# A change to a kernel

A Trainium2 kernel in raw Bass. Each change is traced through the code before it is run; then its result is given, and at the end why.

## The inputs

From the reference program:

~~~python
D_MODEL = 1024
BATCH = 1
SEQ = 128
DEPTH = 1
DEC_BATCH = 1
DEC_SEQ = 512
PAST_LEN = 256
GRID_W = 64
H_Q = 8
H_KV = 2
HD = 128
ROPE_F = HD // 4
ROPE_THETA = 10000.0
Q_BLOCK = 128
D_INNER = 2 * D_MODEL
SSD_P = 64
H_SSD = D_INNER // SSD_P
SSD_G = 8
SSD_N = 128
CONV_K = 5
CHUNK = 128
D_FF = 4 * D_MODEL
ALPHA = (2.0 * DEPTH) ** 0.25
BETA = (8.0 * DEPTH) ** -0.25
EPS = 1e-6
Q_DIM = H_Q * HD
KV_DIM = H_KV * HD
BC_DIM = SSD_G * SSD_N
XBC_DIM = D_INNER + 2 * BC_DIM
DT_DIM = 2 * H_SSD
GATE_DIM = 2 * D_MODEL
IN_DIM = Q_DIM + 2 * KV_DIM + D_INNER + XBC_DIM + DT_DIM + GATE_DIM
SPLIT_IDX = [Q_DIM, Q_DIM + KV_DIM, Q_DIM + 2 * KV_DIM, Q_DIM + 2 * KV_DIM + D_INNER,
             Q_DIM + 2 * KV_DIM + D_INNER + XBC_DIM, Q_DIM + 2 * KV_DIM + D_INNER + XBC_DIM + DT_DIM]
kernel_name = "hybrid_gqa_ssd_diffusion_prefix_step"
~~~

The reference program's inputs, by name, type and shape:

~~~text
x_prompt: float32 [1, 128, 1024]
x_sample: float32 [1, 512, 1024]
cache_k: float32 [1, 1, 256, 2, 128]
cache_v: float32 [1, 1, 256, 2, 128]
state_ssd: float32 [1, 1, 2, 32, 64, 128]
c: float32 [1, 1024]
c_ctx: float32 [1024]
w_mod: float32 [1, 1024, 6144]
b_mod: float32 [1, 6144]
w_in: float32 [1, 1024, 9792]
q_norm: float32 [1, 128]
k_norm: float32 [1, 128]
conv_w: float32 [1, 5, 4096]
conv_b: float32 [1, 4096]
a_log: float32 [1, 2, 32]
dt_bias: float32 [1, 2, 32]
d_skip: float32 [1, 32]
ssd_norm: float32 [1, 2048]
w_attn_o: float32 [1, 1024, 1024]
w_ssd_o: float32 [1, 2048, 1024]
w_out: float32 [1, 1024, 1024]
ln1_g: float32 [1, 1024]
ln1_b: float32 [1, 1024]
w_mlp1: float32 [1, 1024, 4096]
b_mlp1: float32 [1, 4096]
w_mlp2: float32 [1, 4096, 1024]
b_mlp2: float32 [1, 1024]
ln2_g: float32 [1, 1024]
ln2_b: float32 [1, 1024]
~~~

## The kernel

This version passes the check below. Parts that the changes do not touch are left out, as marked.

~~~python
import math
from contextlib import ExitStack, contextmanager
import concourse.bass as bass
from concourse import mybir
F32 = mybir.dt.float32
F32R = mybir.dt.float32r
ACT = mybir.ActivationFunctionType
ALU = mybir.AluOpType
AX = mybir.AxisListType
P = 128
D = 1024
KT = D // P
CTX, LAT, PAST = 128, 512, 256
NT = (CTX + LAT) // P
HQ, HKV, HD = 8, 2, 128
DI = 2 * D
NH, SP_ = 32, 64
NG, NS = 8, 128
R = NH // NG
BC = NG * NS
# ... lines 21 to 23 left out
EPS = 1e-6
SCALE = HD ** -0.5
C_Q = 0
C_Z = HQ * HD + 2 * HKV * HD
C_XBC = C_Z + DI
C_DT = C_XBC + XBC
C_G = C_DT + 2 * NH
TP = CTX + 2 + LAT + 2
HALF = TP // 2
NCONV = CTX + 2 + LAT
BW = 256
K_ID, K_LE, K_GE, K_GT, K_LT, K_ONE, K_COS, K_SIN = (P * n for n in (0, 1, 2, 3, 4, 5, 6, 10))
K_ALL = 14 * P
GRID_W, ROPE_THETA = 64, 10000.0
Q_CONV, Q_CB, Q_SN, Q_B1, Q_BM, Q_C = 0, 160, 192, 208, 240, 288
Q_ALL = 304
def tok(t):
    return 0 if t == 0 else 2 + t * P
def count(sem, step=1, start=0):
    return {"sem": sem, "step": step, "base": start, "k": 0, "round": None, "per": 0}
def value(c, back=0):
    v = c["step"] * (c["base"] + c["k"] - back)
    assert v > 0, "a wait stands where there is something to wait for"
    return v if c["round"] is None else c["round"] * (c["per"] * c["step"]) + v
def step(c, n=1):
    c["k"] += n
    return c["step"]
def due(c, back=0):
    step(c)
    return value(c, back)
def some(c, back=0):
    n = c["base"] + c["k"] - back
    assert c["round"] is None or n > 0, "in a loop every round waits"
    return n > 0
# ... lines 58 to 60 left out
def rounds(eng, n, *counts):
    with eng.Fori(0, n) as i:
        for c, per in counts:
            c["base"], c["k"], c["round"], c["per"] = c["base"] + c["k"], 0, i, per
        yield i
        for c, per in counts:
            assert c["k"] == per, f"{c['sem']}: {c['k']} signals in a round, not {per}"
    for c, per in counts:
        c["base"], c["k"], c["round"] = c["base"] + n * per, 0, None
def build(nc, a, outs):
# ... lines 71 to 85 left out
    with ExitStack() as ctx:
        def sb(n, shape, dt=F32):
            return ctx.enter_context(nc.sbuf_tensor(n, shape, dt))
        def sem(n):
            return ctx.enter_context(nc.semaphore(n))
        raw = sb("raw", [P, 2, KT, BW])
        whi = sb("whi", [P, 2, KT, BW], F32R)
        wlo = sb("wlo", [P, 2, KT, BW], F32R)
        hh = sb("hh", [P, KT, TP], F32R)
        hl = sb("hl", [P, KT, TP], F32R)
        cst = sb("cst", [P, K_ALL])
        colp = sb("colp", [P, Q_ALL])
        siluc = sb("siluc", [P, 2 * KT])
        ssplit = sb("ssplit", [P, KT, 4], F32R)
        modc = sb("modc", [P, 6 * KT, 2])
# ... lines 101 to 105 left out
        mv = sb("mv", [P, NT, 4])
# ... lines 107 to 113 left out
        ident = cst[:, K_ID:K_ID + P]
# ... lines 115 to 127 left out
                                   **{x: y for x, y in zip(names[1:], shape[1:])})
        c0 = Carve()
        xin = c0(NT, D)
# ... lines 131 to 137 stand in the diff
        cvo = c1(2, NCONV)
        cvs = c1(2, NCONV)
        nst = c1(2, NT, P)
# ... lines 141 to 239 left out
        lnr2 = raw[:, 0].rearrange("p (a k) n -> p a (k n)", a=2)
        xq = xo
        acc = ctx.enter_context(nc.psum_tensor("acc", [P, 4, 512], F32))
# ... lines 243 to 250 stand in the diff
            acst_ok acs_out kcr_in kct_out rot_ok
            out_kv zst_out0 zst_out1 gst_out0 gst_out1 qts_out0 qts_out1 score_ready max_ok exp_ok prob_ok
            pv_ready att_hi att_ok att_in av_in
# ... lines 254 to 260 left out
            ff_ok final_ok out_done norm_in g1_in hb_first_out""".split() + [f"mod_in{r}" for r in range(KT)]
        s = {n: ctx.enter_context(nc.semaphore(n)) for n in names}
        OPEN = ("nat_out", "conv_out", "zst_out", "gst_out", "qts_out")
        pair = lambda n: [count(s[n + b], 16, 1 if n in OPEN else 0) for b in "01"]
        W = lambda ap: ap.rearrange("(k p) n -> p k n", p=P)
        w_mod, w_in = W(a["w_mod"][0]), W(a["w_in"][0])
# ... lines 267 to 273 stand in the diff
        U_AO = U_G + 4 * 2 * D // BW
        U_SO = U_AO + KT
        U_OUT = U_SO + KT
# ... lines 277 to 298 left out
                return p // NT if p % NT == NT - 1 else None
            return DI // BW + (p - N_ZP) // 4 if (p - N_ZP) % 4 == 3 else None
        RX, RB, RC = DI // P // 4, BC // P // 4, BC // P // 4
# ... lines 302 to 308 stand in the diff
            sp.dma_start(prow[0:32, 1], cw[P:160]).then_inc(s["rows_in"], 16)
            sp.dma_start(prow[32:64, 1], rows(a["conv_b"])).then_inc(s["rows_in"], 16)
            sp.dma_start(prow[64:80, 1], rows(a["ssd_norm"])).then_inc(s["rows_in"], 16)
            sp.dma_start(prow[80:112, 1], rows(a["b_mlp1"])).then_inc(s["rows_in"], 16)
            sp.dma_start(prow[0:48, 2], rows(a["b_mod"])).then_inc(s["rows_in"], 16)
            sp.dma_start(prow[0:8, 3], a["c_ctx"].rearrange("(c p) -> c p", p=P)).then_inc(s["rows_in"], 16)
# ... lines 315 to 331 stand in the diff
                step(mlo)
            sp.dma_start(wdt, w_in[:, :, C_DT:C_DT + 2 * NH]).then_inc(s["dt_in"], 16)
            sp.dma_start(dtb, a["dt_bias"].rearrange("o a h -> o (a h)")[0].partition_broadcast(P)).then_inc(s["dt_in"], 16)
            sp.dma_start(alg, a["a_log"].rearrange("o a h -> o (a h)")[0].partition_broadcast(P)).then_inc(s["dt_in"], 16)
            with rounds(sp, RX + RB + RC - 1, (raws[0], 1), (raws[1], 1), (mraws[0], 1), (mraws[1], 1),
                        (lo, 2), (mlo, 2)) as i:
# ... lines 338 to 340 left out
                        sp.wait_ge(lo["sem"], value(lo, 2))
                    load(b, w_in[:, :, bass.ds(i * (2 * BW) + (C_XBC + (b + 2) * BW), BW)])
                for b in range(2):
                    step(mlo)
                    sp.wait_ge(mlo["sem"], value(mlo, 2))
                    sp.dma_start(mraw[:, b], w_mod[:, :, bass.ds(i * (2 * BW) + (10 + b) * BW, BW)]).then_inc(mraws[b]["sem"], step(mraws[b]))
# ... lines 347 to 351 left out
                            sp.wait_ge(lo["sem"], value(lo, 2))
# ... lines 353 to 355 left out
                sp.wait_ge(lo["sem"], value(lo, 2))
# ... lines 357 to 359 left out
            sp.dma_start(nrow[:, 0], a["q_norm"][0].partition_broadcast(P)).then_inc(s["norm_in"], 16)
# ... lines 361 to 368 left out
                sp.wait_ge(c["sem"], value(c))
            for c in pair("conv_out"):
                step(c, 2 * 2 * (RB + RC))
                sp.wait_ge(c["sem"], value(c))
# ... lines 373 to 377 left out
                sp.dma_start(flat(bnx[b]), bn_d[c]).then_inc(bnin[b]["sem"], step(bnin[b]))
                sp.dma_start(flat(xs[b]), xs_d[c]).then_inc(xsin[b]["sem"], step(xsin[b]))
# ... lines 380 to 382 left out
                sp.dma_start(ctx_t[b], bct_d[c][:, NG:]).then_inc(ctin[b]["sem"], step(ctin[b]))
# ... lines 384 to 437 left out
                        sp.wait_ge(z["sem"], value(z))
# ... lines 439 to 464 left out
                sp.wait_ge(c["sem"], value(c))
# ... lines 466 to 484 left out
                sp.wait_ge(c["sem"], value(c))
            gat_in = pair("gat_in")
            def gate_in(k):
                sp.dma_start(gat[:, k % 2], g_d[k]).then_inc(gat_in[k % 2]["sem"], step(gat_in[k % 2]))
# ... lines 489 to 502 left out
                    sp.wait_ge(lo["sem"], value(lo, 2))
# ... lines 504 to 511 left out
                sp.wait_ge(c["sem"], value(c))
# ... lines 513 to 520 left out
                        sp.wait_ge(lo["sem"], value(lo, 2))
# ... lines 522 to 533 left out
                    sp.wait_ge(lo["sem"], value(lo, 2))
# ... lines 535 to 539 left out
                        sp.wait_ge(lo["sem"], value(lo, 2))
# ... lines 541 to 544 left out
                        sp.wait_ge(lo["sem"], value(lo, 2))
# ... lines 546 to 549 left out
                        sp.wait_ge(lo["sem"], value(lo, 2))
# ... lines 551 to 557 left out
                    sp.wait_ge(lo["sem"], value(lo, 2))
# ... lines 559 to 562 left out
                    sp.wait_ge(lo["sem"], value(lo, 2))
                load(b % 2, w_2[:, 3 * KT:4 * KT, b * BW:(b + 1) * BW])
            sp.wait_ge(lo["sem"], value(lo, 1))
            sp.dma_start(lnr2[:, 0], a["ln2_g"][0].partition_broadcast(P)).then_inc(s["rows2_in"], 16)
            sp.dma_start(lnr2[:, 1], a["ln2_b"][0].partition_broadcast(P)).then_inc(s["rows2_in"], 16)
            for t in range(NT):
                sp.wait_ge(s["final_ok"], t + 1)
                dst = y_p[0] if t == 0 else y_s[0, (t - 1) * P:t * P]
# ... lines 571 to 573 left out
        def _(po):
# ... lines 575 to 577 left out
            turned, silu = count(s["turned_free"]), count(s["conv_silu"])
            step(turned)
            def store_turned(u, dst):
                po.wait_ge(turned["sem"], due(turned))
                po.dma_start(dst, nst[:, u]).then_inc(nat_out[u]["sem"], step(nat_out[u]))
            def store_conv(u, g):
                po.wait_ge(silu["sem"], due(silu))
                to = bct_d[:, :, g]
                po.dma_start(to[0], cvs[:, u, 0:P]).then_inc(conv_out[u]["sem"], step(conv_out[u]))
                po.dma_start(to[1:NT].rearrange("c p o t -> p c (o t)"),
                                                cvs[:, u, 2 + P:NCONV].rearrange("p (c t) -> p c t", t=P)).then_inc(conv_out[u]["sem"], step(conv_out[u]))
# ... lines 589 to 605 left out
                    po.wait_ge(copied["sem"], due(copied))
                    po.dma_start(qkt_d[h], qts[:, h % 2]).then_inc(qo[h % 2]["sem"], step(qo[h % 2]))
# ... lines 608 to 617 left out
            po.wait_ge(free["sem"], value(free))
# ... lines 619 to 637 left out
                            po.wait_ge(free["sem"], value(free))
                            po.dma_start(z_d.rearrange("t p c -> p t c")[:, part, b * BW:(b + 1) * BW],
                                         zst[:, part]).then_inc(z["sem"], step(z))
# ... lines 641 to 643 left out
                        po.wait_ge(free["sem"], value(free))
                        po.dma_start(g_d[u], gst[:, u % 2]).then_inc(go[u % 2]["sem"], step(go[u % 2]))
# ... lines 646 to 650 left out
            for d, buf in ((0, hF), (1, hB)):
                dst = out_st[0, 0, d].rearrange("(j h) q n -> (h q) j n", h=2)
# ... lines 653 to 673 left out
                po.wait_ge(free["sem"], due(free))
                po.dma_start(m1_d[n], ast[:, n % 2]).then_inc(ao[n % 2]["sem"], step(ao[n % 2]))
            for c in ao:
                po.wait_ge(c["sem"], value(c))
# ... lines 678 to 686 left out
        def _(pe):
            lo, ready, free = count(s["lo_done"]), count(s["acc_ready"]), count(s["acc_free"])
            mlo, mod_used = count(s["mod_lo_done"]), count(s["mod_used"])
            turned, tfree, silu = count(s["turned"]), count(s["turned_free"]), count(s["conv_silu"])
            mcopied = count(s["mod_copied"])
            def mul(out, l, r, first=True, last=True):
                return pe.matmul(out, l, r, start=first, stop=last)
            pe.wait_ge(s["rows_in"], 16 * 9)
            for j, n, q in ((0, P, Q_CONV), (1, 112, P), (2, 48, Q_BM), (3, 16, Q_C)):
                last = pe.transpose(tp[:, 0, q:q + n], prow[0:n, j], ident[0:n, 0:n])
            last.then_inc(s["rows_turned"], 1)
            def mod_block(wh, wl, out):
                for k in range(KT):
                    last_k = k == KT - 1
                    if last_k:
                        mul(out[0:2], ssplit[:, k, 0:2], wl[:, k], False, False)
                    last = mul(out, ssplit[:, k], wh[:, k], k == 0, last_k)
                    if not last_k:
                        mul(out[0:2], ssplit[:, k, 0:2], wl[:, k], False, False)
                return last
            def mod_columns(out, rows, n):
                for j in range(n):
# ... lines 709 to 744 stand in the diff
                    step(free)
                    if some(free, 2):
                        pe.wait_ge(free["sem"], value(free, 2))
                    for k in range(KT):
                        for m, w in ((mh, whi), (mh, wlo), (ml, whi)):
                            last = mul(acc[:, 2 * u, 0:BW], m[:, k, tok(t):tok(t) + P], w[:, slot, k],
                                       k == 0 and w is whi and m is mh, k == KT - 1 and m is ml)
                    last.then_inc(ready["sem"], step(ready))
            def turn_tile(n):
                pe.wait_ge(silu["sem"], due(silu))
                step(tfree)
                if some(tfree, 1):
                    pe.wait_ge(tfree["sem"], value(tfree, 1))
                for t in range(NT):
# ... lines 759 to 769 stand in the diff
                    pe.wait_ge(mlo["sem"], due(mlo))
                    mod_block(mwh[:, b], mwl[:, b], tp[0:4, 2, b * BW:(b + 1) * BW]).then_inc(mod_used["sem"], step(mod_used))
                if turning:
                    turn_tile(3)
                pe.wait_ge(mrows["sem"], due(mrows))
                step(mcopied)
# ... lines 776 to 787 stand in the diff
            pe.wait_ge(s["dt_dve"], 1)
            pe.wait_ge(mcopied["sem"], value(mcopied))
            pe.wait_ge(tfree["sem"], value(tfree))
            for k in range(KT):
                for w, m in ((wdh, hh), (wdh, hl), (wdl, hh)):
# ... lines 793 to 800 left out
                        pe.wait_ge(lo["sem"], due(lo))
                        n_block(b, mh, ml)
            def qkv_block(n):
                pe.wait_ge(lo["sem"], due(lo))
                n_block(n % 2, hh, hl)
            turned, tfree = count(s["qk_turned"]), count(s["qk_copied"])
            def turn_heads(n):
                pe.wait_ge(s["rot_ok"], n + 1)
                step(tfree, 2)
                if some(tfree, 2):
                    pe.wait_ge(tfree["sem"], value(tfree, 2))
                for h in range(2):
                    for t in range(NT):
                        dst = tp[:, 2 * h + 1, 0:P] if t == 0 else tp[:, 2 * h, (t - 1) * P:t * P]
                        last = pe.transpose(dst, rot[:, n % 2, t, h * HD:(h + 1) * HD], ident)
                    last.then_inc(turned["sem"], step(turned))
# ... lines 817 to 843 left out
            pe.wait_ge(tfree["sem"], value(tfree))
# ... lines 845 to 853 left out
            last.then_inc(turned["sem"], step(turned))
            step(tfree)
            pieces = count(s["acc_ready"])
            def z_tile(p):
                slot, t, u = p // NT % 2, p % NT, p % 2
                if t == 0:
                    pe.wait_ge(lo["sem"], due(lo))
                step(free)
                pe.wait_ge(free["sem"], value(free, 2))
# ... lines 863 to 866 left out
                last.then_inc(ready["sem"], step(ready))
            def gate_piece(n):
                unit, half = n // 2, n % 2
                slot, sub = unit // 2 % 2, unit % 2
                if n % 4 == 0:
                    pe.wait_ge(lo["sem"], due(lo))
                step(free)
                pe.wait_ge(free["sem"], value(free, 2))
# ... lines 875 to 879 left out
                last.then_inc(ready["sem"], step(ready))
# ... lines 881 to 892 left out
                pe.wait_ge(btin["sem"], due(btin))
                pe.wait_ge(ctin[b]["sem"], due(ctin[b]))
                if some(qok):
                    pe.wait_ge(qok["sem"], value(qok))
                for g in range(NG):
                    last = mul(tp[:, g // 4, (g % 4) * P:(g % 4 + 1) * P], btx[:, g], ctx_t[b][:, g])
                last.then_inc(cbr["sem"], step(cbr))
# ... lines 900 to 902 left out
                        pe.wait_ge(hbin[q // 2]["sem"], due(hbin[q // 2]))
                    step(car)
                    if some(car, 1):
                        pe.wait_ge(car["sem"], value(car, 1))
                else:
                    if some(stc):
                        pe.wait_ge(stc["sem"], value(stc))
# ... lines 910 to 924 left out
                last.then_inc(quad["sem"], step(quad))
# ... lines 926 to 930 left out
                        pe.wait_ge(xd["sem"], due(xd))
                    states(q, b, sbk, c)
                pe.wait_ge(m_ok["sem"], due(m_ok))
# ... lines 934 to 936 left out
                        pe.wait_ge(qok["sem"], value(qok, 2))
# ... lines 938 to 940 left out
                last.then_inc(grp["sem"], step(grp))
# ... lines 942 to 945 left out
            pe.wait_ge(tfree["sem"], value(tfree))
            products(0)
            pe.wait_ge(bnin[0]["sem"], due(bnin[0]))
# ... lines 949 to 953 left out
            pe.wait_ge(qok["sem"], value(qok))
            pe.wait_ge(stc["sem"], value(stc))
# ... lines 956 to 960 left out
                        pe.wait_ge(h0c["sem"], value(h0c, 2))
# ... lines 962 to 964 left out
                    last.then_inc(h0t["sem"], step(h0t))
# ... lines 966 to 974 left out
                        pe.wait_ge(bnin[j % 2]["sem"], due(bnin[j % 2]))
                    pe.wait_ge(xwo["sem"], due(xwo))
                    step(bfree)
                    if some(bfree, 2):
                        pe.wait_ge(bfree["sem"], value(bfree, 2))
# ... lines 980 to 982 left out
                    last.then_inc(bst["sem"], step(bst))
# ... lines 984 to 986 left out
                    pe.wait_ge(bfree["sem"], value(bfree))
                    pe.wait_ge(h0c["sem"], value(h0c))
                b = (c + 1) % 2
                products(b)
                pe.wait_ge(bnin[b]["sem"], due(bnin[b]))
# ... lines 992 to 995 left out
            pe.wait_ge(free["sem"], value(free))
            pe.wait_ge(qok["sem"], value(qok))
# ... lines 998 to 1007 left out
                        pe.wait_ge(expd["sem"], value(expd, 2))
# ... lines 1009 to 1015 left out
                        pe.wait_ge(expd["sem"], value(expd, 2))
                    for r in range(R):
                        last = mul(acc[:, 2 * u, r * P:(r + 1) * P], qT[:, R * g + r, LAT:], qT[:, HQ + g, LAT:])
                last.then_inc(score["sem"], step(score))
# ... lines 1020 to 1170 left out
        def _(act):
# ... lines 1172 to 1175 left out
            def split_hi(slot):
                act.wait_ge(raws[slot]["sem"], due(raws[slot]))
                act.activation(whi[:, slot], raw[:, slot], ACT.Copy).then_inc(hi["sem"], step(hi))
            var, dev = count(s["var_ok"]), count(s["dev_ok"])
            def roots(ap):
                act.wait_ge(var["sem"], due(var))
                act.activation(ap, ap, ACT.Sqrt).then_inc(dev["sem"], step(dev))
            def out_of_acc(dst, src, func):
                act.wait_ge(ready["sem"], due(ready))
                act.activation(dst, src, func).then_inc(free["sem"], step(free))
            act.wait_ge(s["rows_turned"], 1)
            act.wait_ge(s["turned_free"], 1)
            act.activation(siluc[:], tp[:, 0, Q_C:Q_C + 2 * KT], ACT.Silu).then_inc(steps["sem"], step(steps))
# ... lines 1189 to 1223 stand in the diff
            nat_out, conv_out = pair("nat_out"), pair("conv_out")
            step(tfree)
            def evacuate(n):
                act.wait_ge(padded["sem"], due(padded))
                out_of_acc(xpad[:, n % 2, 2:2 + TP].rearrange("p (a b) -> p a b", a=2),
                           acc[:, 2 * (n % 2):2 * (n % 2) + 2, 0:HALF], ACT.Copy)
            def smooth(n, stored):
# ... lines 1231 to 1234 left out
                act.activation(cvs[:, n % 2], cvo[:, n % 2], ACT.Silu).then_inc(silu["sem"], step(silu))
            def turned_out(n):
                act.wait_ge(turned["sem"], due(turned))
# ... lines 1238 to 1240 left out
                act.activation(nst[:, n % 2, 0], tp[:, 1, 0:P], ACT.Copy)
                act.activation(nst[:, n % 2, 1:NT].rearrange("p t c -> p (t c)"), tp[:, 0], ACT.Copy).then_inc(tfree["sem"], step(tfree))
            mraws = pair("mraw_in")
            def split_mod_hi(b):
                act.wait_ge(mraws[b]["sem"], due(mraws[b]))
# ... lines 1246 to 1252 stand in the diff
                    if n % 2 == 0:
                        split_mod_hi(n // 2)
                    else:
                        split_hi(n // 2)
                    if turning and n:
# ... lines 1258 to 1265 stand in the diff
            padded = count(s["conv_ok"])
# ... lines 1267 to 1273 stand in the diff
                xbc_round(True, False)
            with rounds(act, RB, *every, *turning, *storing):
                xbc_round(True, True)
            with rounds(act, RC, *every, *storing):
                xbc_round(False, True)
            act.wait_ge(s["dt_in"], 48)
            act.activation(wdh[:], wdt, ACT.Copy).then_inc(s["dt_act"], 1)
            act.activation(alg, alg, ACT.Exp).then_inc(steps["sem"], step(steps))
            act.wait_ge(s["dt_pe"], 1)
            act.activation(dtt.rearrange("p (a b) -> p a b", a=2), tp[0:2 * NH, 0:2, 0:HALF], ACT.Copy).then_inc(s["dt_act"], 1)
# ... lines 1284 to 1286 left out
            def heads_out(n):
                for h in range(2):
# ... lines 1289 to 1292 left out
                    act.activation(qts[:, h, 0:LAT], tp[:, 2 * h], ACT.Copy).then_inc(qc["sem"], step(qc))
# ... lines 1294 to 1300 left out
            def decays_in(n):
                c, g = n // NG, n % NG
                src = acs_d[:, c, R * g:R * g + R].rearrange("d r t -> d (r t)").partition_broadcast(P)
# ... lines 1304 to 1434 left out
            def exps(n):
# ... lines 1436 to 1439 left out
                if n < N_SCORE:
                    sc = acc[:, 2 * u:2 * u + 2].rearrange("p a b -> p (a b)")[:, 0:LAT + PAST]
                    act.activation(pr[:, u], sc, ACT.Exp, bias=sm[:, u, 0:1], scale=SCALE,
                                             accum_out=sm[:, u, 4:5]).then_inc(ex["sem"], step(ex))
                else:
                    for r in range(R):
                        last = act.activation(pr[:, u, r * P:(r + 1) * P], acc[:, 2 * u, r * P:(r + 1) * P], ACT.Exp,
                                              bias=sm[:, u, r:r + 1], scale=SCALE, accum_out=sm[:, u, 4 + r:5 + r])
# ... lines 1448 to 1512 left out
            half, msum, mhi = count(s["w_half"]), count(s["merge_sum"]), count(s["merge_hi"])
# ... lines 1514 to 1543 left out
            def modulate(t):
# ... lines 1545 to 1549 left out
                for k in range(ks.stop):
                    last = act.activation(hft[:, t % 2, k], turned_at(t, k), ACT.Identity,
                                          bias=modc[:, 3 * KT + k, m:m + 1], scale=modc[:, 4 * KT + k, m:m + 1])
# ... lines 1553 to 1592 left out
        def _(dve):
# ... lines 1594 to 1596 left out
            def do(ins):
                ins.then_inc(dv["sem"], step(dv))
                dve.wait_ge(dv["sem"], value(dv))
            def split_lo(slot):
                dve.wait_ge(hi["sem"], due(hi))
                dve.tensor_tensor(wlo[:, slot], raw[:, slot], whi[:, slot].bitcast(F32), ALU.subtract).then_inc(lo["sem"], step(lo))
            def over(ap, *shape):
                return ap.unsqueeze(len(ap.shape)).broadcast_to([P, *shape])
# ... lines 1605 to 1607 left out
            dve.wait_ge(s["rows_turned"], 1)
            dve.tensor_copy(colp[:], tp[:, 0, 0:Q_ALL]).then_inc(s["turned_free"], 1)
            dve.wait_ge(s["turned_free"], 1)
            var, dev = count(s["var_ok"]), count(s["dev_ok"])
            def statistics(t, src):
                for j in range(2):
                    last = dve.bn_stats(st6[:, t, j], src[:, j * 512:(j + 1) * 512])
                do(last)
                do(dve.bn_aggr(mv[:, t, 0:2], st6[:, t, 0:2].rearrange("p a b -> p (a b)")))
            def gathered(t):
                do(dve.bn_aggr(mv[:, t, 0:2], st6[:, t].rearrange("p a b -> p (a b)")))
            def deviations():
                dve.tensor_scalar(mv[:, :, 2], mv[:, :, 1], EPS, None, ALU.add).then_inc(var["sem"], step(var))
                inverses()
            def inverses():
                dve.wait_ge(dev["sem"], due(dev))
                do(dve.reciprocal(mv[:, :, 2], mv[:, :, 2]))
                do(dve.scalar_tensor_tensor(mv[:, :, 3], mv[:, :, 0], -1.0, mv[:, :, 2], ALU.mult, ALU.mult))
# ... lines 1626 to 1628 left out
            def normed(t, dst, src):
                return dve.tensor_scalar(dst, src, mv[:, t, 2:3], mv[:, t, 3:4], ALU.mult, ALU.add)
            dve.wait_ge(s["cond_hi"], 1)
            dve.tensor_tensor(ssplit[:, :, 2:4], siluc[:].rearrange("p (c k) -> p k c", k=KT),
                              ssplit[:, :, 0:2].bitcast(F32), ALU.subtract).then_inc(s["cond_lo"], 1)
            mhi, mlo = count(s["mod_hi_done"]), count(s["mod_lo_done"])
# ... lines 1635 to 1672 stand in the diff
                o, x = cvo[:, n % 2], xpad[:, n % 2]
                step(silu)
                if some(silu, 2):
                    dve.wait_ge(silu["sem"], value(silu, 2))
                do(dve.tensor_scalar(o, x[:, 0:NCONV], w(0), colp[:, bass.ds(ct + Q_CB, 1)], ALU.mult, ALU.add))
                for t in range(1, TAPS):
                    ins = dve.scalar_tensor_tensor(o, x[:, t:t + NCONV], w(t), o, ALU.mult, ALU.add)
# ... lines 1680 to 1686 stand in the diff
                    convolve(n, i * 4 + n)
                    if n % 2 == 1:
                        split_lo(n // 2)
                    else:
                        split_mod_lo(mwl[:, n // 2], mraw[:, n // 2], mwh[:, n // 2])
                dve.wait_ge(mcols["sem"], due(mcols))
                dst = modc[:, bass.ds(i * 4 + 2 * KT, 4)]
                bias = colp[:, bass.ds(i * 4 + (Q_BM + 2 * KT), 4)]
                parts = tp[:, 3, 0:16].rearrange("p (b c) -> p b c", c=4)
                do(dve.tensor_tensor(dst, parts[:, :, 0:2], over(bias, 4, 2), ALU.add))
                dve.tensor_tensor(dst, dst, parts[:, :, 2:4], ALU.add).then_inc(cmod["sem"], step(cmod))
            dve.wait_ge(cmod["sem"], value(cmod))
            dve.tensor_scalar(modc[:, 4 * KT:5 * KT], modc[:, 4 * KT:5 * KT], 1.0, None, ALU.add).then_inc(s["modc_ok"], 1)
            dve.wait_ge(s["dt_in"], 48)
            dve.wait_ge(s["dt_act"], 1)
            dve.tensor_tensor(wdl[:], wdt, wdh[:].bitcast(F32), ALU.subtract).then_inc(s["dt_dve"], 1)
# ... lines 1703 to 1706 left out
            def squared(n):
# ... lines 1708 to 1711 left out
                dve.tensor_scalar(msf, msf, 1.0 / HD, EPS, ALU.mult, ALU.add).then_inc(var["sem"], step(var))
                split_lo(n % 2)
            def rotated(n):
# ... lines 1715 to 1733 left out
                dve.tensor_tensor(rot[:, n % 2, 1:NT], q[:, 1:NT], t5[:, 1:NT], ALU.add).then_inc(s["rot_ok"], 1)
# ... lines 1735 to 1740 left out
            squared(0)
            dve.wait_ge(s["dt_act"], 3)
            do(dve.tensor_tensor(dts[:], dtu[:, 2], dtu[:, 1], ALU.add))
# ... lines 1744 to 1750 stand in the diff
            dve.wait_ge(s["dt_act"], 5)
            dve.wait_ge(s["dt_act"], 4)
            dve.tensor_tensor(dta[:], tp[:, 1, 0:NT * 2 * NH].rearrange("p (t h) -> p t h", t=NT), dtu[:, 1], ALU.subtract)
            do(dve.tensor_reduce(kmx, dtu[:, 1], AX.X, ALU.max))
            dve.tensor_tensor(dta[:], dta[:], over(kmx, NT, 2 * NH), ALU.add)
# ... lines 1756 to 1918 left out
            def maxima(n):
                u = n % 2
                dve.wait_ge(score["sem"], due(score))
                if n < N_SCORE:
                    sc = acc[:, 2 * u:2 * u + 2].rearrange("p a b -> p (a b)")[:, 0:LAT + PAST]
                    do(dve.tensor_reduce(sm[:, u, 8:9], sc, AX.X, ALU.max))
                    dve.tensor_scalar(sm[:, u, 0:1], sm[:, u, 8:9], -SCALE, None, ALU.mult).then_inc(mx["sem"], step(mx))
                else:
                    sc = acc[:, 2 * u].rearrange("p (r t) -> p r t", r=R)
# ... lines 1928 to 1939 left out
            def att_lower(h):
                dve.wait_ge(ahi["sem"], due(ahi))
                if h < HQ:
                    cols = (slice(h, h + 1), slice(CTX + 2, NCONV))
                    src = tp[:, 2 + h % 2].unsqueeze(1)
                else:
                    cols = (slice(R * (h - HQ), R * (h - HQ) + R), slice(0, CTX))
                    src = tp[:, 2 + h % 2].rearrange("p (r t) -> p r t", r=R)
# ... lines 1948 to 2010 left out
            gbo, msum, mhi, mok = count(s["gb_ok"]), count(s["merge_sum"]), count(s["merge_hi"]), count(s["merge_ok"])
# ... lines 2012 to 2153 left out
def kernel(**inputs):
# ... lines 2155 to 2165 left out
    consts = np.concatenate([p.astype(np.float32) for p in parts] + [table(cos, cos), table(-sin, sin)], 1).astype(np.float32)
# ... lines 2167 to 2176 left out
~~~

## The check

Each version is built for the chip and then run in the instruction-level simulator with its race detector on. The run must end, and the outputs must be finite and agree with the reference within bounds. A version can fail by a data race, a semaphore race, a deadlock, NaN or inf, wrong values, a read of memory that it has not written, or a refusal by the build. The simulator fills memory that was never written with NaN and refuses most reads of bytes that still belong to an earlier tile.

## Change 1, to the kernel above

~~~diff
--- before.py
+++ after.py
@@ -131,7 +131,6 @@
         prow = c0(4, P)
         hf = c0(2, TP)
         mod0 = c0(KT, KT, BW)
-        mrow0 = mod0[0:4, 0].rearrange("p k n -> p (k n)")
         c1 = Carve()
         mraw = c1(2, KT, BW)
         xpad = c1(2, TP + 2)
@@ -243,8 +242,9 @@
         tp = ctx.enter_context(nc.psum_tensor("tp", [P, 4, 512], F32))
         pair_of = lambda n: (acc if n % 4 < 2 else tp)[:, 2 * (n % 2):2 * (n % 2) + 2]
         turned_at = lambda t, k: (tp[:, 2 * (t % 2) + k // 4] if t < NT - 1 else acc[:, 1 + 2 * (k // 4)])[:, (k % 4) * P:(k % 4 + 1) * P]
-        modp = tp[:, 2, 0:8 * KT].rearrange("p (b c) -> p b c", c=4)
-        names = """rows_in rows_turned x_in xn_ok hi_of_h h_ok modc_ok mod_used mod_hi_done mod_lo_done
+        modp = acc[:, 3, 0:4 * KT].rearrange("p (b c) -> p b c", c=2)
+        x_bank = lambda k: (tp[:, 2 * (k % 2)], tp[:, 2 * (k % 2) + 1, 0:P])
+        names = """rows_in rows_turned x_in xn_ok x_turned x_free0 x_free1 hi_of_h h_ok modc_ok mod_used mod_hi_done mod_lo_done
             mod_rows mod_cols cond_hi cond_lo raw_in0 raw_in1 mraw_in0 mraw_in1 hi_done lo_done w_half
             acc_ready acc_free dve_step act_step conv_ok conv_silu turned turned_free nat_out0 nat_out1
             conv_out0 conv_out1 dt_in dt_dve dt_act dt_pe
@@ -267,7 +267,7 @@
         w_ao, w_so, w_out = W(a["w_attn_o"][0]), W(a["w_ssd_o"][0]), W(a["w_out"][0])
         w_1, w_2 = W(a["w_mlp1"][0]), W(a["w_mlp2"][0])
         block = ctx.enter_context(nc.Block())
-        U_XBC = KT
+        U_XBC = 0
         U_QKV = U_XBC + 2 * XBC // BW
         U_Z = U_QKV + 6 * NT
         U_G = U_Z + DI // BW * NT
@@ -302,7 +302,7 @@
         NKC = PAST // P
         @block.sync
         def _(sp):
-            sp.dma_start(cst[:], a["consts"]).then_inc(s["rows_in"], 16)
+            sp.dma_start(cst[:, 0:K_COS], a["consts"][:, 0:K_COS]).then_inc(s["rows_in"], 16)
             cw = a["conv_w"][0].rearrange("t (c p) -> (t c) p", p=P)
             rows = lambda ap: ap.rearrange("o (c p) -> (o c) p", p=P)
             sp.dma_start(prow[:, 0], cw[0:P]).then_inc(s["rows_in"], 16)
@@ -315,17 +315,20 @@
             sp.dma_start(prow[8:16, 3], rows(a["c"])).then_inc(s["rows_in"], 16)
             raws, mraws = pair("raw_in"), pair("mraw_in")
             lo, mlo = count(s["lo_done"]), count(s["mod_lo_done"])
-            step(mlo, KT)
             def load(slot, src):
                 sp.dma_start(raw[:, slot], src).then_inc(raws[slot]["sem"], step(raws[slot]))
             sp.dma_start(mod0[:, 0], w_mod[:, :, 0:BW]).then_inc(s["mod_in0"], 16)
             sp.dma_start(xin[:, 0], a["x_prompt"][0]).then_inc(s["x_in"], 16)
             sp.dma_start(xin[:, 1:NT], a["x_sample"][0].rearrange("(t p) d -> p t d", p=P)).then_inc(s["x_in"], 16)
-            for r in range(1, KT):
-                sp.dma_start(mod0[:, r], w_mod[:, :, r * BW:(r + 1) * BW]).then_inc(s[f"mod_in{r}"], 16)
-            for b in range(2):
-                load(b, w_in[:, :, C_XBC + b * BW:C_XBC + (b + 1) * BW])
-                step(lo)
+            def mod_in(*rs):
+                for r in rs:
+                    sp.dma_start(mod0[:, r], w_mod[:, :, r * BW:(r + 1) * BW]).then_inc(s[f"mod_in{r}"], 16)
+            mod_in(4, 1, 5)
+            load(0, w_in[:, :, C_XBC:C_XBC + BW])
+            mod_in(2, 6, 3, 7)
+            load(1, w_in[:, :, C_XBC + BW:C_XBC + 2 * BW])
+            step(lo, 2)
+            sp.dma_start(cst[:, K_COS:], a["consts"][:, K_COS:]).then_inc(s["norm_in"], 16)
             sp.wait_ge(s["h_ok"], KT)
             for b in range(2):
                 sp.dma_start(mraw[:, b], w_mod[:, :, (8 + b) * BW:(9 + b) * BW]).then_inc(mraws[b]["sem"], step(mraws[b]))
@@ -709,36 +712,38 @@
                     last = mul(out[:, j], rows[0:4, j * P:(j + 1) * P], ident[0:4, 0:4])
                 return last
             pe.wait_ge(s["cond_lo"], 1)
-            for r in range(KT):
-                pe.wait_ge(mlo["sem"], due(mlo))
-                mod_block(whi[:, r % 2], wlo[:, r % 2], acc[0:4, r // 2, r % 2 * BW:(r % 2 + 1) * BW]).then_inc(mod_used["sem"], step(mod_used))
-            pe.wait_ge(s["mod_rows"], 1)
-            mod_columns(modp, mrow0, 2 * KT).then_inc(s["mod_cols"], 1)
-            def turn_x(src, ok, n):
-                pe.wait_ge(s[ok], n)
+            for p in range(KT // 2):
+                for r in (p, p + KT // 2):
+                    pe.wait_ge(s[f"mod_in{r}"], 16)
+                    for c in (2 * r, 2 * r + 1):
+                        for k in range(KT):
+                            last = mul(modp[:, c], mod0[:, r, k, c % 2 * P:(c % 2 + 1) * P],
+                                       siluc[:].rearrange("p (c k) -> p k c", k=KT)[:, k], k == 0, k == KT - 1)
+                    last.then_inc(mod_used["sem"], step(mod_used))
+                if p == 0:
+                    pe.wait_ge(s["xn_ok"], NT)
+                for k in (2 * p, 2 * p + 1):
+                    if p:
+                        pe.wait_ge(s[f"x_free{k % 2}"], p)
+                    late, early = x_bank(k)
+                    for t in range(NT):
+                        last = pe.transpose(late[:, (t - 1) * P:t * P] if t else early, xin[:, t, k * P:(k + 1) * P], ident)
+                    last.then_inc(s["x_turned"], 1)
+            def t_pass(slot, sub, u, mh, ml, k0=0, first=True, end=True, rows=None):
                 for k in range(KT):
-                    step(free)
-                    if some(free, 2):
-                        pe.wait_ge(free["sem"], value(free, 2))
-                    u = k % 2
-                    for t in range(NT):
-                        dst = acc[:, 2 * u + 1, 0:P] if t == 0 else acc[:, 2 * u, (t - 1) * P:t * P]
-                        last = pe.transpose(dst, src[:, t, k * P:(k + 1) * P], ident)
-                    last.then_inc(ready["sem"], step(ready))
-            turn_x(xin, "xn_ok", NT)
-            def t_pass(slot, sub, u, mh, ml, k0=0, first=True, end=True):
-                for k in range(KT):
+                    if rows is not None:
+                        pe.wait_ge(rows, k + 1)
                     for w, m in ((whi, mh), (whi, ml), (wlo, mh)):
                         for half in range(2):
                             last = mul(acc[:, 2 * u + half, 0:HALF], w[:, slot, k, sub * P:(sub + 1) * P],
                                        m[:, k0 + k, half * HALF:(half + 1) * HALF],
                                        first and k == 0 and w is whi and m is mh, end and k == KT - 1 and w is wlo)
                 return last
-            def t_unit(slot, sub, u, mh, ml):
+            def t_unit(slot, sub, u, mh, ml, rows=None):
                 step(free)
                 if some(free, 2):
                     pe.wait_ge(free["sem"], value(free, 2))
-                t_pass(slot, sub, u, mh, ml).then_inc(ready["sem"], step(ready))
+                t_pass(slot, sub, u, mh, ml, rows=rows).then_inc(ready["sem"], step(ready))
             def n_block(slot, mh, ml):
                 for t in range(NT):
                     u = (NT * slot + t) % 2
@@ -759,11 +764,11 @@
                     dst = tp[:, 1, 0:P] if t == 0 else tp[:, 0, (t - 1) * P:t * P]
                     last = pe.transpose(dst, cvs[:, n % 2, tok(t):tok(t) + P], ident)
                 last.then_inc(turned["sem"], step(turned))
-            def xbc_round(turning):
+            def xbc_round(turning, begun=True):
                 for n in range(4):
                     if n % 2 == 0:
                         pe.wait_ge(lo["sem"], due(lo))
-                    t_unit(n // 2, n % 2, n % 2, hh, hl)
+                    t_unit(n // 2, n % 2, n % 2, hh, hl, s["h_ok"] if n == 0 and not begun else None)
                     if turning and n:
                         turn_tile(n - 1)
                 for b in range(2):
@@ -776,12 +781,12 @@
                 pe.wait_ge(mcopied["sem"], value(mcopied, 1))
                 out = tp[:, 3, 0:16].rearrange("p (b c) -> p b c", c=4)
                 mod_columns(out, mrow, 4).then_inc(mcols["sem"], step(mcols))
-            mrows, mcols = count(s["mod_rows"], 1, 1), count(s["mod_cols"], 1, 1)
-            pe.wait_ge(s["h_ok"], KT)
+            mrows, mcols = count(s["mod_rows"]), count(s["mod_cols"])
             step(tfree)
-            step(mcopied)
+            step(mcopied, KT // 2)
             every = [(lo, 2), (ready, 4), (free, 4), (mlo, 2), (mod_used, 2), (mcopied, 1), (mrows, 1), (mcols, 1)]
-            with rounds(pe, RX + RB, *every, (turned, 4), (tfree, 4), (silu, 4)):
+            xbc_round(True, False)
+            with rounds(pe, RX + RB - 1, *every, (turned, 4), (tfree, 4), (silu, 4)):
                 xbc_round(True)
             with rounds(pe, RC, *every):
                 xbc_round(False)
@@ -1189,35 +1194,25 @@
             act.wait_ge(steps["sem"], value(steps))
             act.activation(ssplit[:, :, 0:2], siluc[:].rearrange("p (c k) -> p k c", k=KT), ACT.Copy).then_inc(s["cond_hi"], 1)
             mhi, mod_used = count(s["mod_hi_done"]), count(s["mod_used"])
-            for r in range(KT):
-                act.wait_ge(s[f"mod_in{r}"], 16)
-                step(mod_used)
-                if some(mod_used, 2):
-                    act.wait_ge(mod_used["sem"], value(mod_used, 2))
-                act.activation(whi[:, r % 2], mod0[:, r], ACT.Copy).then_inc(mhi["sem"], step(mhi))
-                if r == NT:
-                    roots(mv[:, :, 2])
-            act.wait_ge(mod_used["sem"], value(mod_used))
-            act.activation(mrow0, acc[0:4].rearrange("p a b -> p (a b)"), ACT.Copy).then_inc(s["mod_rows"], 1)
-            def modulated(buf, hi_ok, lo_ok, sc, sh):
-                h, l = count(s[hi_ok]), count(s[lo_ok])
-                for k in range(KT):
-                    u = k % 2
-                    act.wait_ge(ready["sem"], due(ready))
-                    step(l)
-                    if some(l, 2):
-                        act.wait_ge(l["sem"], value(l, 2))
-                    for m, (dst, src) in enumerate(((buf[:, u, 0:CTX], acc[:, 2 * u + 1, 0:CTX]),
-                                                    (buf[:, u, CTX + 2:NCONV], acc[:, 2 * u, 0:LAT]))):
-                        last = act.activation(dst, src, ACT.Identity, bias=modc[:, sh * KT + k, m:m + 1],
-                                              scale=modc[:, sc * KT + k, m:m + 1])
-                    last.then_inc(free["sem"], step(free))
-                    act.wait_ge(free["sem"], value(free))
-                    act.activation(hh[:, k], buf[:, u], ACT.Copy).then_inc(h["sem"], step(h))
-            act.wait_ge(s["mod_copied"], 1)
+            step(mod_used, KT)
+            roots(mv[:, :, 2])
             act.wait_ge(s["pad_ok"], 1)
-            modulated(hf, "hi_of_h", "h_ok", 1, 0)
-            split_hi(0)
+            for p in range(KT // 2):
+                k = 2 * p
+                act.wait_ge(s["mod_copied"], p + 1)
+                act.wait_ge(s["x_turned"], k + 1)
+                if p:
+                    act.wait_ge(s["h_ok"], k - 1)
+                late, early = x_bank(k)
+                for m, (dst, src) in enumerate(((hf[:, 0, 0:CTX], early), (hf[:, 0, CTX + 2:NCONV], late))):
+                    last = act.activation(dst, src, ACT.Identity, bias=modc[:, k, m:m + 1], scale=modc[:, KT + k, m:m + 1])
+                last.then_inc(s["x_free0"], 1)
+                act.wait_ge(s["x_free0"], p + 1)
+                act.activation(hh[:, k], hf[:, 0], ACT.Copy).then_inc(s["hi_of_h"], 1)
+                act.wait_ge(s["x_free1"], p + 1)
+                act.activation(hh[:, k + 1], hf[:, 1], ACT.Copy).then_inc(s["hi_of_h"], 1)
+                if p == 1:
+                    split_hi(0)
             split_hi(1)
             conv, silu = count(s["conv_ok"]), count(s["conv_silu"])
             turned, tfree = count(s["turned"]), count(s["turned_free"])
@@ -1246,7 +1241,7 @@
                 step(mod_used)
                 act.wait_ge(mod_used["sem"], value(mod_used, 2))
                 act.activation(mwh[:, b], mraw[:, b], ACT.Copy).then_inc(mhi["sem"], step(mhi))
-            mrows, mrow_used = count(s["mod_rows"], 1, 1), count(s["mod_cols"], 1, 1)
+            mrows = count(s["mod_rows"])
             def xbc_round(turning, stored):
                 for n in range(4):
                     evacuate(n)
@@ -1258,8 +1253,6 @@
                         turned_out(n - 1)
                     smooth(n, stored)
                 act.wait_ge(mod_used["sem"], value(mod_used))
-                step(mrow_used)
-                act.wait_ge(mrow_used["sem"], value(mrow_used, 1))
                 act.activation(mrow, tp[0:4, 2], ACT.Copy).then_inc(mrows["sem"], step(mrows))
                 if turning:
                     turned_out(3)
@@ -1267,7 +1260,7 @@
             step(conv, 2)
             act.wait_ge(s["h_ok"], KT)
             every = [(ready, 4), (free, 4), (hi, 2), (raws[0], 1), (raws[1], 1), (conv, 4), (padded, 4), (silu, 4),
-                     (mraws[0], 1), (mraws[1], 1), (mhi, 2), (mod_used, 2), (mrows, 1), (mrow_used, 1)]
+                     (mraws[0], 1), (mraws[1], 1), (mhi, 2), (mod_used, 2), (mrows, 1)]
             turning = [(turned, 4), (tfree, 4), (nat_out[0], 2), (nat_out[1], 2)]
             storing = [(conv_out[0], 4), (conv_out[1], 4)]
             with rounds(act, RX, *every, *turning):
@@ -1635,38 +1628,39 @@
             def split_mod_lo(dst, src, upper):
                 dve.wait_ge(mhi["sem"], due(mhi))
                 dve.tensor_tensor(dst, src, upper.bitcast(F32), ALU.subtract).then_inc(mlo["sem"], step(mlo))
-            for r in range(KT):
-                split_mod_lo(wlo[:, r % 2], mod0[:, r], whi[:, r % 2])
-                if r == 0:
-                    dve.wait_ge(s["x_in"], 32)
-                if r < NT:
-                    statistics(r, xin[:, r])
-                if r == NT - 1:
-                    dve.tensor_scalar(mv[:, :, 2], mv[:, :, 1], EPS, None, ALU.add).then_inc(var["sem"], step(var))
-                if r == NT:
-                    inverses()
+            dve.wait_ge(s["x_in"], 32)
+            for t in range(NT):
+                statistics(t, xin[:, t])
+            deviations()
             for t in range(NT):
                 normed(t, xin[:, t], xin[:, t]).then_inc(s["xn_ok"], 1)
-            dve.wait_ge(s["mod_cols"], 1)
-            shift = modc[:, 0:2 * KT]
-            do(dve.tensor_tensor(shift, modp[:, :, 0:2], over(colp[:, Q_BM:Q_BM + 2 * KT], 2 * KT, 2), ALU.add))
-            do(dve.tensor_tensor(shift, shift, modp[:, :, 2:4], ALU.add))
-            dve.tensor_scalar(modc[:, KT:2 * KT], modc[:, KT:2 * KT], 1.0, None, ALU.add).then_inc(s["mod_copied"], 1)
-            def split_h(buf, hi_ok, lo_ok):
-                h = count(s[hi_ok])
-                for k in range(KT):
-                    dve.wait_ge(h["sem"], due(h))
-                    dve.tensor_tensor(hl[:, k], buf[:, k % 2], hh[:, k].bitcast(F32), ALU.subtract).then_inc(s[lo_ok], 1)
-            split_h(hf, "hi_of_h", "h_ok")
-            split_lo(0)
+            def lower_h(k):
+                dve.wait_ge(s["hi_of_h"], k + 1)
+                dve.tensor_tensor(hl[:, k], hf[:, k % 2], hh[:, k].bitcast(F32), ALU.subtract).then_inc(s["h_ok"], 1)
+            for p in range(KT // 2):
+                k = 2 * p
+                bias = lambda n: over(colp[:, Q_BM + n:Q_BM + n + 2], 2, 2)
+                dve.wait_ge(s["mod_used"], k + 2)
+                dve.tensor_tensor(modc[:, k:k + 2], modp[:, k:k + 2], bias(k), ALU.add)
+                dve.scalar_tensor_tensor(modc[:, KT + k:KT + k + 2], modp[:, KT + k:KT + k + 2], 1.0, bias(KT + k),
+                                         ALU.add, ALU.add).then_inc(s["mod_copied"], 1)
+                dve.wait_ge(s["mod_copied"], p + 1)
+                dve.wait_ge(s["x_turned"], k + 2)
+                late, early = x_bank(k + 1)
+                for m, (dst, src) in enumerate(((hf[:, 1, 0:CTX], early), (hf[:, 1, CTX + 2:NCONV], late))):
+                    last = dve.tensor_scalar(dst, src, modc[:, KT + k + 1, m:m + 1], modc[:, k + 1, m:m + 1], ALU.mult, ALU.add)
+                last.then_inc(s["x_free1"], 1)
+                lower_h(k)
+                lower_h(k + 1)
+                if p == 1:
+                    split_lo(0)
             split_lo(1)
             conv = count(s["conv_ok"])
-            dve.wait_ge(s["acc_free"], KT)
             for u in range(2):
                 dve.memset(xpad[:, u, 0:2], 0.0).then_inc(conv["sem"], step(conv))
             silu = count(s["conv_silu"])
-            cmod, mcols = count(s["mod_copied"]), count(s["mod_cols"], 1, 1)
-            step(cmod)
+            cmod, mcols = count(s["mod_copied"]), count(s["mod_cols"])
+            step(cmod, KT // 2)
             def convolve(n, ct):
                 dve.wait_ge(free["sem"], due(free))
                 w = lambda t: colp[:, bass.ds(ct + (Q_CONV + t * 32), 1)]
@@ -1680,7 +1674,6 @@
                     if t < TAPS - 1:
                         do(ins)
                 ins.then_inc(conv["sem"], step(conv))
-            step(free, KT)
             with rounds(dve, RX + RB + RC, (free, 4), (conv, 4), (hi, 2), (lo, 2), (dv, 17), (cmod, 1),
                         (mcols, 1), (mhi, 2), (mlo, 2)) as i:
                 for n in range(4):
@@ -1744,7 +1737,7 @@
             do(dve.tensor_scalar(dtu[:, 0], dts[:], 1e-37, None, ALU.max))
             do(dve.tensor_tensor(dta[:], dts[:], mid(alg), ALU.mult))
             dve.tensor_scalar(dta[:], dta[:], -1.0, None, ALU.mult).then_inc(s["dt_dve"], 1)
-            dve.wait_ge(s["norm_in"], 32)
+            dve.wait_ge(s["norm_in"], 48)
             rotated(0)
             squared(1)
             rotated(1)
~~~

### Trace

Step 1. Hunks in order.
- `mrow0` is removed.
- `modp` moves from tp bank 2 to acc bank 3, columns 0:32, two per block. `x_bank` gives tp banks 0/1 (even k) and 2/3 (odd k). New semaphores are x_turned, x_free0 and x_free1.
- `U_XBC` goes from KT to 0.
- SP: cst is loaded in two DMAs, the second counted on norm_in. The mod0 and raw loads are reordered, and `step(mlo, KT)` goes.
- PE: direct F32 products into modp, interleaved with x transposes into tp. `t_pass` gains per-row waits. One xbc round is peeled, and mrows, mcols and mcopied get new starts.
- ACT: mod splits and `modulated` are replaced by a p loop on even k. `mrow_used` is removed.
- DVE: statistics, modp+bias into modc, odd k into hf[:, 1], `lower_h`. The acc_free wait and `step(free, KT)` are removed. norm_in goes from 32 to 48.

Step 2. Inputs. rows_in still gets nine DMAs (cst, two into prow row 0/1 from conv_w, conv_b, ssd_norm, b_mlp1, b_mod, c_ctx, c), and PE waits 16*9. The first cst part is columns 0:768, which covers ident. The rest, COS and SIN, is first needed in `rotated(0)`, behind `wait_ge(s["norm_in"], 48)`. The old 32 was two DMAs, so 48 is all three in full. The full count of all three means that all data landed.

Step 3. Product shapes. `mod0[:, r, k, 128 cols]` is the F32 stationary operand and siluc's [P,2] view with step 8 is the F32 moving one; the output is [128,2] in modp[:, c]. For p=0, r=0 and 4 give c=0,1 and 8,9. DVE reads modp[:, 0:2] and modp[:, 8:10]. For p=3, r=3 and 7 give 6,7 and 14,15, again the read ones. Each c finishes its k loop before the next c starts, so a `start` that clears bank 3's bits breaks no open group, and data stay. `(modp + 1.0) + bias` is the old scale, and bias [P,2,2] matches. Values hold.

Step 4. Counts. mod_used: 8 from PE, and ACT does `step(mod_used, KT)`. DVE waits 2, 4, 6, 8. mod_copied: 4, with PE and DVE both stepping KT//2. The first xbc round takes mcopied to 5 and waits 4, which is met. mod_rows and mod_cols start at 0 everywhere. ready and free: the eight signals of `turn_x` and of `modulated` are gone, and so are `step(free, KT)` and the KT in U_XBC. mlo: SP has stepped 2 before its loop, then waits 1 at round 0, matching DVE's fresh count. PE rounds are 1 + (RX+RB-1) + RC = 1+5+2 = 8, DVE's eight. All agree.

Step 5. Can the x pipeline stall? PE p=0 waits xn_ok 5; DVE reaches it through `deviations`, whose root ACT runs before its p loop. ACT p=0 needs mod_copied 1 and x_turned 1. DVE then needs x_turned 2. PE p=1 needs x_free0 ≥ 1 and x_free1 ≥ 1, both given in p=0. ACT's split_hi(0) at p=1 needs raw_in0, which SP issues without waiting. DVE's split_lo(0) follows lower_h(3). No cycle appears.

Step 6. hf. ACT overwrites hf[:, 0] at p=1 after `h_ok` ≥ 1, which is lower_h(0); at p=3 it waits h_ok ≥ 5, lower_h(4). DVE overwrites hf[:, 1] after lower_h of the previous odd k, which waited for ACT's copy. Pads: ACT waits pad_ok before any hi_of_h, and DVE reads only behind hi_of_h. The buffer is guarded.

Step 7. tp banks. The first transposes into tp bank 0 follow cond_lo, hence ACT's siluc read and DVE's colp read. k=2 waits x_free0 ≥ 1 and k=3 waits x_free1 ≥ 1. In the peeled round, the n=0 unit waits h_ok up to 8, so all tp and modp reads have ended before n=1 writes acc banks 2/3 and before turn_tile.

Step 8. Removed waits. `acc_free` KT before the xpad memset: xpad lies at floats 4096 to 5387 of the region, over xin (0:5120) and prow. DVE has waited x_turned 8, after PE's last xin read, and prow was read before rows_turned. `mrow_used`: ACT writes mrow after mod_used of the current round, and those matmuls follow the last round's mod_columns in PE order. MATMULs complete in program order, so this closes. mraw loads wait h_ok 8, after all mod0 and xin reads.

Step 9. Does anything hold PE out of acc bank 3 while DVE reads it? DVE at p=0 does `wait_ge(s["mod_used"], 2)`, then reads modp[:, 0:2] and modp[:, 8:10]. PE after its second mod_used signal does the k=0 and k=1 transposes, then at p=1 `pe.wait_ge(s["mod_in1"], 16)` and `mul(modp[:, 2], ...)`, the same bank 3 on all 128 partitions. Its waits since then are xn_ok 5 and the weight DMAs. xn_ok is raised by `normed`, ahead of DVE's modp reads, and SP issues those DMAs with no wait on DVE. The wait on `x_free` stands below the products.

Step 10. Middle and last trips. At p=2, PE has passed x_free1 ≥ 1, so DVE's p=0 reads are over. DVE's p=1 reads come after lower_h(0) and lower_h(1), which follow x_free1 = 1. PE needs only that same signal, five transposes, mod_in2 and mod_in6 before writing modp[:, 4]. At p=3 PE holds x_free1 ≥ 2, and DVE's p=2 reads are likewise open. No PE wait on mod_copied exists in the loop.

Step 11. Are disjoint columns enough? The Trainium skill's PSUM page says that TensorE write and VectorE read in one bank × quadrant collide even at disjoint columns, and asks for a guard by bank. The kernel does so elsewhere: ACT's siluc read of tp bank 0 waits turned_free 1, DVE's colp read of that bank, although both only read. So transposes and DMA latency give distance at p=1, but no order.

Step 12. Weighing. Counts, shapes, hf, tp and overlays close. The one open place is acc bank 3: PE's products of pair p+1 against DVE's reads of pair p, unordered for p=0, 1 and 2. Bytes are disjoint, so values would come out right in a model without banks, which leaves some chance of passing. The forecast is a PSUM bank conflict reported as a data race.

Verdict before the run: it fails with a data race (chance of passing: 30 in 100).

### Result

The version failed with a data race.

~~~text
PsumBankConflict: PSUM bank conflict (core 0): PE WRITE(acc) and the earlier DVE READ(acc) both use PSUM bank 3, partitions 0-31, and nothing orders them: the earlier instruction is DVE instruction #29 and engine PE is only synchronized with DVE instructions through #27.
Prior Instruction I-10723 : DVE TensorScalarPtr out=[dt.float32@modc_set+16:[[96, 128], [1, 4]]] in=[dt.float32@acc_set+1552:[[2048, 128], [1, 4]], 1, dt.float32@colp_set+248:[[304, 128], [1, 2], [0, 2]]] op0=AluOpType.add reverse0=False op1=AluOpType.add reverse1=False apply_transpose=False is_tensor_scalar_addr=False is_scalar_tensor_tensor=True is_tensor_tensor_scan=False negate_second_output=False  update:S[mod_copied]++1
Current Instruction I-951 :  PE Matmult wait:S[mod_in1]>=16 out=[dt.float32@acc_set+1540:[[2048, 128], [1, 2]]] in=[dt.float32@siluc_set:[[16, 128], [8, 2]], dt.float32@arena_49_set+8968:[[26536, 128], [1, 128]]] start_tensor_calc=True stop_tensor_calc=False tile_size=(128, 128) tile_position=(0, 0) 
Prior Instruction Traceback:
  File
~~~

## Trying a fix

Step 9 found it: acc_set+1540 is `modp[:, 2]`, PE's first pair-1 product; acc_set+1552 is `modp[:, 8:10]`, DVE #29. Both lie in bank 3. One repair is to order each pair's products after the previous reads; `mod_copied`, raised by #29, supplies this. Step 10's later pairs are covered.

~~~diff
--- before.py
+++ after.py
@@ -714,4 +714,6 @@
             pe.wait_ge(s["cond_lo"], 1)
             for p in range(KT // 2):
+                if p:
+                    pe.wait_ge(s["mod_copied"], p)
                 for r in (p, p + KT // 2):
                     pe.wait_ge(s[f"mod_in{r}"], 16)
~~~

Before pair p, PE waits for the second DVE read of pair p-1, which follows the first in DVE's queue. That signal needs only products and transposes PE has already issued, ACT's earlier rows and DMAs without a wait on PE, so no cycle closes. No signal is added and every count stays. After the last pair, bank 3 is rewritten only behind `h_ok` 8. A hidden fault in left-out lines, such as another `norm_in` wait, remains the main risk. Chance of passing: 86 in 100.

The patched version passed the check.

The pass bears out the forecast: no wait cycle and no further fault showed, `norm_in` included. The try's list of what the signal needs is short of at least two things: from p = 2 on also `pad_ok`, which is raised in left-out lines, and at p = 3 also ACT's `split_hi(0)`, which waits only for `raw_in0`. It was not run on a chip. The patch cures the fault with real order between DVE's reads of one pair and PE's next products, whose overlap it gives up; the direct products stay. By the code, moving the `x_free` wait of k = 2p above the products would also do, as ACT raises `x_free0` behind `mod_copied`; that was not run.

## Why change 1 failed

The deciding rule, in the message and on the Trainium skill's PSUM page, goes by bank and 32-partition quadrant. Before the change `modp` lay in tp bank 2 and was filled in one batch; PE wrote tp again only behind `h_ok` at KT, after DVE's reads. On a chip an overlap raises `PSUM_COLLISION`, and colliding reads mostly return wrong data; whether the two overlap in time there was not run.

The trace in hindsight. The trace's forecast was right. Step 9 decided it by naming the missing order, and step 11 supplied the bank rule.

One detail in step 10 is false: "mod_in2 and mod_in6 before writing modp[:, 4]". Column 4 belongs to r=2 and needs `mod_in2` alone; `mod_in6` guards r=6, columns 12 and 13. PE also passes `x_free0` ≥ 1 there, which does not order DVE's p=1 reads.

The failing run settles p=0. The open reads of p=1 and p=2 follow from the code and were not reported, as that run stopped first; the patched version's wait covers them too. In step 2, the claim that the old 32 was two DMAs rests partly on left-out lines.

To carry over. When a change splits a batch of PSUM products into parts that another engine reads while TensorE goes on, check for each next part that TensorE writes another bank, or other 32-partition quadrants of the same bank, or waits for the earlier parts' reads there; disjoint columns give no order.
